# Rescheduling of the modulation-vector groups: from the down-projection stages to the gate/up stages of the feed-forward blocks

A Trainium2 kernel in raw Bass, reviewed for correctness before it was run.

## The reference

~~~python
import math
import jax
import jax.numpy as jnp
from jax import lax
import numpy as np
D_MODEL = 1024
BATCH = 1
SEQ = 512
DEPTH = 2
GRID_W = 64
CTX_LEN = 256
F32 = jnp.float32
EPS = 1e-6
NEG = -1e30
N_MOD = 9
FFN_RESIDUAL = 0.5
D_FF = 256 * math.ceil(8 * D_MODEL / 3 / 256)
HEAD_DIM = 64
A_Q_HEADS = D_MODEL // (2 * HEAD_DIM)
A_KV_HEADS = max(1, A_Q_HEADS // 4)
WINDOW = 128
BLOCK = 128
ROPE_BASE = 10000.0
R_DIM = 64
R_HEADS = D_MODEL // (2 * R_DIM)
R_CHUNK = 128
R_MIN_EXP = 5.0
A_Q_W = A_Q_HEADS * HEAD_DIM
A_KV_W = A_KV_HEADS * HEAD_DIM
R_W = R_HEADS * R_DIM
Q_WIDTHS = (A_Q_W, R_W, R_W)
KV_WIDTHS = (A_KV_W, A_KV_W, R_W, R_W)
Q_SIDE = sum(Q_WIDTHS)
IN_W = Q_SIDE + sum(KV_WIDTHS)
MIX_W = A_Q_W + R_W
HY_EMB = 33
HY_ORDER = 64
HY_SHORT = 3
HY_MAX_DECAY = math.log(1e-2) / 0.3
HY_MIN_DECAY = math.log(1e-2) / 1.5
N_EVEN = (DEPTH + 1) // 2
N_ODD = DEPTH // 2
kernel_name = 'hybrid_swa_retention_hyena_prefix_dit'
def rmsnorm(x, g):
    xf = x.astype(F32)
    y = xf * lax.rsqrt(jnp.mean(xf * xf, -1, keepdims=True) + EPS)
    return (y * g.astype(F32)).astype(x.dtype)
def adaln_in(x, g, m, i):
    return rmsnorm(x, g) * (1.0 + m[:, :, 3 * i + 1]) + m[:, :, 3 * i]
def adaln_out(x, y, g, m, i, w):
    return x + w * m[:, :, 3 * i + 2] * rmsnorm(y, g)
def swiglu(h, w_gate, w_up, w_down):
    return (jax.nn.silu(h @ w_gate) * (h @ w_up)) @ w_down
def macaron_half(s, m, i, g_pre, g_post, w_gate, w_up, w_down):
    h = adaln_in(s, g_pre, m, i)
    return adaln_out(s, swiglu(h, w_gate, w_up, w_down), g_post, m, i, FFN_RESIDUAL)
def split_cols(z, widths):
    idx = np.cumsum(widths)[:-1].tolist()
    return jnp.split(z, idx, axis=-1)
def heads(a, d):
    return a.reshape(a.shape[0], a.shape[1], -1, d)
def axial_rope(L):
    n_rows = L // GRID_W
    row = jnp.repeat(jnp.arange(n_rows, dtype=F32), GRID_W)
    col = jnp.tile(jnp.arange(GRID_W, dtype=F32), n_rows)
    nf = HEAD_DIM // 4
    inv = ROPE_BASE ** (-jnp.arange(nf, dtype=F32) / nf)
    ang = jnp.concatenate([row[:, None] * inv, col[:, None] * inv], -1)
    return jnp.cos(ang), jnp.sin(ang)
def line_rope(L, d):
    inv = ROPE_BASE ** (-jnp.linspace(0.0, 1.0, d // 2, dtype=F32))
    ang = jnp.arange(L, dtype=F32)[:, None] * inv
    return jnp.cos(ang), jnp.sin(ang)
def apply_rope(x, cos, sin):
    half = x.shape[-1] // 2
    x1, x2 = x[..., :half], x[..., half:]
    c, s = cos[None, :, None], sin[None, :, None]
    return jnp.concatenate([x1 * c - x2 * s, x1 * s + x2 * c], -1).astype(x.dtype)
def window_attention(q, k, v, kc, vc, sink):
    Bn, L, Hq, dh = q.shape
    G = k.shape[2]
    R = Hq // G
    nb = L // BLOCK
    T = BLOCK
    qb = q.reshape(Bn, nb, T, G, R, dh)
    pad = ((0, 0), (T, T), (0, 0), (0, 0))
    kp = jnp.pad(k, pad).reshape(Bn, nb + 2, T, G, dh)
    vp = jnp.pad(v, pad).reshape(Bn, nb + 2, T, G, dh)
    kb = jnp.concatenate([kp[:, :-2], kp[:, 1:-1], kp[:, 2:]], axis=2)
    vb = jnp.concatenate([vp[:, :-2], vp[:, 1:-1], vp[:, 2:]], axis=2)
    qi = jnp.arange(T)[:, None]
    kj = jnp.arange(3 * T)[None, :]
    kpos = jnp.arange(nb)[:, None, None] * T - T + kj
    valid = (jnp.abs(kj - T - qi) <= WINDOW)[None] & (kpos >= 0) & (kpos < L)
    scale = HEAD_DIM ** -0.5
    s_loc = jnp.einsum('bnqgrd,bnkgd->bngrqk', qb, kb).astype(F32) * scale
    s_loc = jnp.where(valid[None, :, None, None], s_loc, NEG)
    s_ctx = jnp.einsum('bnqgrd,bcgd->bngrqc', qb, kc).astype(F32) * scale
    s_sink = jnp.broadcast_to(sink.astype(F32).reshape(G, R)[None, None, :, :, None, None],
                              s_loc.shape[:-1] + (1,))
    p = jax.nn.softmax(jnp.concatenate([s_loc, s_ctx, s_sink], -1), axis=-1).astype(v.dtype)
    o = (jnp.einsum('bngrqk,bnkgd->bnqgrd', p[..., :3 * T], vb)
         + jnp.einsum('bngrqc,bcgd->bnqgrd', p[..., 3 * T:-1], vc))
    return o.reshape(Bn, L, Hq * dh)
def context_attention(qc, kc, vc, sink):
    Bn, C, Hq, dh = qc.shape
    G = kc.shape[2]
    R = Hq // G
    qg = qc.reshape(Bn, C, G, R, dh)
    s = jnp.einsum('bqgrd,bkgd->bgrqk', qg, kc).astype(F32) * HEAD_DIM ** -0.5
    s_sink = jnp.broadcast_to(sink.astype(F32).reshape(G, R)[None, :, :, None, None], s.shape[:-1] + (1,))
    p = jax.nn.softmax(jnp.concatenate([s, s_sink], -1), axis=-1)[..., :-1].astype(vc.dtype)
    return jnp.einsum('bgrqk,bkgd->bqgrd', p, vc).reshape(Bn, C, Hq * dh)
def retention_chunks(q, k, v, log_g, s0):
    Bn, L, H, _ = q.shape
    dv = v.shape[-1]
    n = L // R_CHUNK
    T = R_CHUNK
    idx = jnp.arange(T, dtype=F32)
    diff = idx[:, None] - idx[None, :]
    d_in = jnp.where(diff[None] >= 0, jnp.exp(jnp.maximum(diff, 0.0)[None] * log_g[:, None, None]), 0.0)
    d_q = jnp.exp((idx + 1.0)[None, :] * log_g[:, None])
    d_k = jnp.exp((T - 1.0 - idx)[None, :] * log_g[:, None])
    d_c = jnp.exp(T * log_g)
    def to_chunks(a):
        return a.astype(F32).reshape(Bn, n, T, H, -1).transpose(1, 0, 3, 2, 4)
    def step(S, inp):
        qi, ki, vi = inp
        att = jnp.einsum('bhtd,bhsd->bhts', qi, ki) * d_in
        o = (jnp.einsum('bhts,bhse->bhte', att, vi)
             + jnp.einsum('bhtd,bhde->bhte', qi, S) * d_q[None, :, :, None])
        S = S * d_c[None, :, None, None] + jnp.einsum('bhsd,bhse->bhde', ki * d_k[None, :, :, None], vi)
        return S, o
    S, o = lax.scan(step, s0, (to_chunks(q), to_chunks(k), to_chunks(v)))
    return o.transpose(1, 0, 3, 2, 4).reshape(Bn, L, H, dv), S
def retention_final_state(k, v, log_g):
    L = k.shape[1]
    w = jnp.exp((L - 1.0 - jnp.arange(L, dtype=F32))[:, None] * log_g[None, :])
    return jnp.einsum('bthd,bthe,th->bhde', k.astype(F32), v.astype(F32), w)
def retention_out(o, g):
    o = o * lax.rsqrt(jnp.mean(o * o, -1, keepdims=True) + EPS)
    return o.reshape(o.shape[0], o.shape[1], -1).astype(g.dtype) * jax.nn.silu(g)
def even_mixer(h, hc, w_in, sink, decay_logit, w_out, rope_a, rope_r, ctx_full):
    lg_f = jax.nn.log_sigmoid(decay_logit[0].astype(F32))
    lg_b = jax.nn.log_sigmoid(decay_logit[1].astype(F32))
    z = h @ w_in
    aq, rq, rg = split_cols(z[..., :Q_SIDE], Q_WIDTHS)
    ak, av, rk, rv = split_cols(z[..., Q_SIDE:], KV_WIDTHS)
    aq = apply_rope(heads(aq, HEAD_DIM), *rope_a)
    ak = apply_rope(heads(ak, HEAD_DIM), *rope_a)
    av = heads(av, HEAD_DIM)
    rq = apply_rope(heads(rq, R_DIM), *rope_r)
    rk = apply_rope(heads(rk, R_DIM), *rope_r) * R_DIM ** -0.5
    rv = heads(rv, R_DIM)
    if ctx_full:
        zc = hc @ w_in
        aqc, rqc, rgc = split_cols(zc[..., :Q_SIDE], Q_WIDTHS)
        akc, avc, rkc, rvc = split_cols(zc[..., Q_SIDE:], KV_WIDTHS)
    else:
        akc, avc, rkc, rvc = split_cols(hc @ w_in[:, Q_SIDE:], KV_WIDTHS)
    akc, avc = heads(akc, HEAD_DIM), heads(avc, HEAD_DIM)
    rkc, rvc = heads(rkc, R_DIM) * R_DIM ** -0.5, heads(rvc, R_DIM)
    if ctx_full:
        aqc, rqc = heads(aqc, HEAD_DIM), heads(rqc, R_DIM)
        zero = jnp.zeros((hc.shape[0], R_HEADS, R_DIM, R_DIM), F32)
        oc_f, s_f = retention_chunks(rqc, rkc, rvc, lg_f, zero)
        oc_b, s_b = retention_chunks(rqc[:, ::-1], rkc[:, ::-1], rvc[:, ::-1], lg_b, zero)
        yc = jnp.concatenate([context_attention(aqc, akc, avc, sink),
                              retention_out(oc_f + oc_b[:, ::-1], rgc)], -1) @ w_out
    else:
        s_f = retention_final_state(rkc, rvc, lg_f)
        s_b = retention_final_state(rkc[:, ::-1], rvc[:, ::-1], lg_b)
        yc = None
    o_f, _ = retention_chunks(rq, rk, rv, lg_f, s_f)
    o_b, _ = retention_chunks(rq[:, ::-1], rk[:, ::-1], rv[:, ::-1], lg_b, s_b)
    a = window_attention(aq, ak, av, akc, avc, sink)
    y = jnp.concatenate([a, retention_out(o_f + o_b[:, ::-1], rg)], -1) @ w_out
    return y, yc
def hyena_filter(L, f0, fb0, f1, fb1, f2, fb2, f3, freq):
    t = jnp.linspace(0.0, 1.0, L, dtype=F32)[:, None]
    bands = (HY_EMB - 1) // 2
    w = 2.0 * math.pi * jnp.arange(L, dtype=F32)[:, None] / L
    f = jnp.linspace(1e-4, bands - 1, bands, dtype=F32)[None]
    z = jnp.concatenate([t, jnp.cos(f * w), -jnp.sin(f * w)], -1)
    fr = freq.astype(F32)
    a = jnp.sin(fr * (z @ f0.astype(F32) + fb0.astype(F32)))
    a = jnp.sin(fr * (a @ f1.astype(F32) + fb1.astype(F32)))
    a = jnp.sin(fr * (a @ f2.astype(F32) + fb2.astype(F32)))
    k = (a @ f3.astype(F32)).reshape(L, 2, D_MODEL)
    deltas = jnp.abs(jnp.linspace(HY_MIN_DECAY, HY_MAX_DECAY, D_MODEL, dtype=F32))
    k = k * jnp.exp(-t * deltas)[:, None, :]
    return k[:, 0], k[:, 1]
def bidir_fftconv(u, k_f, k_b, bias):
    L = u.shape[1]
    k = jnp.concatenate([k_f, jnp.zeros_like(k_f[:1]), k_b[:0:-1]], 0)
    uf = jnp.fft.rfft(u.astype(F32), n=2 * L, axis=1)
    kf = jnp.fft.rfft(k, n=2 * L, axis=0)
    y = jnp.fft.irfft(uf * kf[None], n=2 * L, axis=1)[:, :L]
    return (y + u.astype(F32) * bias.astype(F32)).astype(u.dtype)
def short_conv(z, w, b):
    L = z.shape[1]
    half = HY_SHORT // 2
    zp = jnp.pad(z, ((0, 0), (half, half), (0, 0)))
    return sum(zp[:, i:i + L] * w[i] for i in range(HY_SHORT)) + b
def hyena_mixer(h, w_in, b_in, w_sh, b_sh, f0, fb0, f1, fb1, f2, fb2, f3, freq, bias, w_out):
    L = h.shape[1]
    z = short_conv(h @ w_in + b_in, w_sh, b_sh)
    x0, x1, v = jnp.split(z, 3, axis=-1)
    k_f, k_b = hyena_filter(L, f0, fb0, f1, fb1, f2, fb2, f3, freq)
    y = x0 * bidir_fftconv(v * x1, k_f, k_b, bias)
    return y @ w_out
def setup_inputs(seed: int = 0) -> dict:
    key = jax.random.key(seed)
    ks = iter(jax.random.split(key, 32))
    D = D_MODEL
    def nrm(shape, s):
        return jax.random.normal(next(ks), shape, F32) * s
    expo = jnp.arange(R_HEADS, dtype=F32) + R_MIN_EXP
    decay0 = jnp.log(2.0 ** expo - 1.0)
    return {
        'x': nrm((BATCH, SEQ, D), 1.0),
        'c': nrm((BATCH, D), 1.0),
        'ctx': nrm((BATCH, CTX_LEN, D), 1.0),
        'c_ctx': nrm((D,), 1.0),
        'w_mod': nrm((DEPTH, D, N_MOD * D), 0.5 * D ** -0.5),
        'b_mod': nrm((DEPTH, N_MOD * D), 0.02),
        'norm_pre': 1.0 + nrm((DEPTH, 3, D), 0.02),
        'norm_post': 1.0 + nrm((DEPTH, 3, D), 0.02),
        'ffn_gate': nrm((DEPTH, 2, D, D_FF), D ** -0.5),
        'ffn_up': nrm((DEPTH, 2, D, D_FF), D ** -0.5),
        'ffn_down': nrm((DEPTH, 2, D_FF, D), D_FF ** -0.5),
        'mix_w_in': nrm((N_EVEN, D, IN_W), D ** -0.5),
        'attn_sink': nrm((N_EVEN, A_Q_HEADS), 0.5),
        'ret_decay': decay0 + nrm((N_EVEN, 2, R_HEADS), 0.1),
        'mix_w_out': nrm((N_EVEN, MIX_W, D), MIX_W ** -0.5),
        'hy_w_in': nrm((N_ODD, D, 3 * D), D ** -0.5),
        'hy_b_in': nrm((N_ODD, 3 * D), 0.02),
        'hy_short_w': nrm((N_ODD, HY_SHORT, 3 * D), HY_SHORT ** -0.5),
        'hy_short_b': nrm((N_ODD, 3 * D), 0.02),
        'hy_f0': nrm((N_ODD, HY_EMB, HY_ORDER), HY_EMB ** -0.5),
        'hy_fb0': nrm((N_ODD, HY_ORDER), 0.1),
        'hy_f1': nrm((N_ODD, HY_ORDER, HY_ORDER), HY_ORDER ** -0.5),
        'hy_fb1': nrm((N_ODD, HY_ORDER), 0.1),
        'hy_f2': nrm((N_ODD, HY_ORDER, HY_ORDER), HY_ORDER ** -0.5),
        'hy_fb2': nrm((N_ODD, HY_ORDER), 0.1),
        'hy_f3': nrm((N_ODD, HY_ORDER, 2 * D), 0.05 * HY_ORDER ** -0.5),
        'hy_freq': 1.0 + nrm((N_ODD, HY_ORDER), 0.02),
        'hy_bias': nrm((N_ODD, D), 1.0),
        'hy_w_out': nrm((N_ODD, D, D), D ** -0.5),
    }
def reference(x, c, ctx, c_ctx, w_mod, b_mod, norm_pre, norm_post, ffn_gate, ffn_up, ffn_down,
              mix_w_in, attn_sink, ret_decay, mix_w_out, hy_w_in, hy_b_in, hy_short_w, hy_short_b,
              hy_f0, hy_fb0, hy_f1, hy_fb1, hy_f2, hy_fb2, hy_f3, hy_freq, hy_bias, hy_w_out):
    Bn, L, D = x.shape
    rope_a = axial_rope(L)
    rope_r = line_rope(L, R_DIM)
    sc = jax.nn.silu(c)
    scc = jax.nn.silu(c_ctx)[None]
    last_reader = DEPTH - 1 if (DEPTH - 1) % 2 == 0 else DEPTH - 2
    for l in range(DEPTH):
        ctx_live = l <= last_reader
        ctx_full = l < last_reader
        m = (sc @ w_mod[l] + b_mod[l]).reshape(Bn, 1, N_MOD, D)
        mc = (scc @ w_mod[l] + b_mod[l]).reshape(1, 1, N_MOD, D)
        x = macaron_half(x, m, 0, norm_pre[l, 0], norm_post[l, 0], ffn_gate[l, 0], ffn_up[l, 0], ffn_down[l, 0])
        if ctx_live:
            ctx = macaron_half(ctx, mc, 0, norm_pre[l, 0], norm_post[l, 0],
                               ffn_gate[l, 0], ffn_up[l, 0], ffn_down[l, 0])
        h = adaln_in(x, norm_pre[l, 1], m, 1)
        hc = adaln_in(ctx, norm_pre[l, 1], mc, 1) if ctx_live else None
        if l % 2 == 0:
            e = l // 2
            y, yc = even_mixer(h, hc, mix_w_in[e], attn_sink[e], ret_decay[e], mix_w_out[e],
                               rope_a, rope_r, ctx_full)
        else:
            o = l // 2
            hp = (hy_w_in[o], hy_b_in[o], hy_short_w[o], hy_short_b[o], hy_f0[o], hy_fb0[o], hy_f1[o],
                  hy_fb1[o], hy_f2[o], hy_fb2[o], hy_f3[o], hy_freq[o], hy_bias[o], hy_w_out[o])
            y = hyena_mixer(h, *hp)
            yc = hyena_mixer(hc, *hp) if ctx_full else None
        x = adaln_out(x, y, norm_post[l, 1], m, 1, 1.0)
        x = macaron_half(x, m, 2, norm_pre[l, 2], norm_post[l, 2], ffn_gate[l, 1], ffn_up[l, 1], ffn_down[l, 1])
        if ctx_full:
            ctx = adaln_out(ctx, yc, norm_post[l, 1], mc, 1, 1.0)
            ctx = macaron_half(ctx, mc, 2, norm_pre[l, 2], norm_post[l, 2],
                               ffn_gate[l, 1], ffn_up[l, 1], ffn_down[l, 1])
    return x
_drawn_inputs = setup_inputs
def setup_inputs(seed=0):
    import zlib
    import numpy as np
    out = dict(_drawn_inputs(seed))
    spreads = {}
    factors = {'norm_pre': 3.172,
     'norm_post': 5.307,
     'attn_sink': 64.0,
     'hy_b_in': 6.024,
     'hy_short_b': 5.597,
     'hy_fb0': 4.56,
     'hy_fb1': 4.791,
     'hy_fb2': 2.941,
     'hy_freq': 8.0}
    for name, (base, spread) in spreads.items():
        noise = np.random.default_rng([zlib.crc32(name.encode()), seed]).standard_normal(out[name].shape)
        drawn = base * np.exp(spread * noise) if base else spread * noise
        out[name] = jnp.asarray(drawn.astype(out[name].dtype))
    for name, factor in factors.items():
        out[name] = (out[name] * factor).astype(out[name].dtype)
    return out
~~~

## The kernel before

This version passed the check below.

Parts that the change does not touch are left out, as marked.

~~~python
from contextlib import ExitStack
import math
import numpy as np
import concourse.bass as bass
from concourse import mybir
F32 = mybir.dt.float32
F32R = mybir.dt.float32r
ALU = mybir.AluOpType
ACT = mybir.ActivationFunctionType
AX = mybir.AxisListType
P = 128
D = 1024
KT = D // P
SEQ = 512
CTX = 256
ALL = SEQ + CTX
D_FF = 2816
FT = D_FF // P
HALF_TILES = (12, 10)
HEAD = 64
HEADS = 8
EPS = 1e-6
NEG = -1e30
QK_SCALE = HEAD ** -0.5
RING = 4
BANKS = 4
IN_TILES = 22
MASK_W = 3 * P
HB = 256
POS_TILES = 8
HID = 64
EMB = 33
PAIRS = 8
PARTS = 12
NMOD = 9
SHIFT, SCALE, GATE = range(3)
MODS_FOR = {(0, 0, SCALE): 2, (0, 0, GATE): 12, (0, 1, SCALE): 12, (0, 1, GATE): 12, (0, 2, SCALE): 12, (0, 2, GATE): 12,
            (1, 0, SCALE): 17, (1, 0, GATE): 21, (1, 1, SCALE): 21, (1, 1, GATE): 21, (1, 2, SCALE): 21, (1, 2, GATE): 21}
AK, AV, AQ, RV, RK, RQ, RG = [12], [13], [0, 1, 2, 3], [18, 19, 20, 21], [14, 15, 16, 17], [4, 5, 6, 7], [8, 9, 10, 11]
FIRST = RQ[:3] + RG[:1] + AQ + AK + AV
ORDER = FIRST + RQ[3:] + RK + RV + RG[1:]
WITH_CTX = AK + AV + RV + RK
ROTATED = [t for t in FIRST if t in AK + AQ + RQ]
FIRST_CTX = FIRST.index(AK[0])
FIRST_SPLITS = [()] + [(n + 3,) for n in range(1, len(FIRST) - 1)] + [()]
KEY_TILES = ALL // P
PAIRS_QK = HEADS // 2 * (SEQ // P)
CHUNKS = SEQ // P
def make_slots():
    slots = [("rot", [t], SEQ) for t in RQ[3:]]
    for (a, b), rows, ctx in ((RK[0:2], "rot", "keys"), (RK[2:4], "rot", "keys"), (RV[0:2], "val", "val_ctx"), (RV[2:4], "val", "val_ctx")):
        slots += [(rows, [a], SEQ), (ctx, [a, b], CTX), (rows, [b], SEQ)]
    return slots + [("gate", [t], SEQ) for t in RG[1:]]
SLOTS = make_slots()
LAST_SLOT = {t: s for s, (_, ts, _) in enumerate(SLOTS) for t in ts}
FIRST_SLOT = {t: s for s, (_, ts, _) in reversed(list(enumerate(SLOTS))) for t in ts}
SLOT_START = {s: t for t, s in FIRST_SLOT.items()}
PARTIAL = [s for s, (_, ts, _) in enumerate(SLOTS) if LAST_SLOT[ts[-1]] > s]
ROT_SLOTS = [s for s, (kind, _, _) in enumerate(SLOTS) if kind == "rot"]
VAL_SLOTS = [s for s, (kind, _, _) in enumerate(SLOTS) if kind in ("val", "val_ctx")]
COPY_SLOTS = [s for s, (kind, _, _) in enumerate(SLOTS) if kind != "rot"]
ALL_ROT, ALL_VAL = len(ROTATED) + len(ROT_SLOTS), 1 + len(VAL_SLOTS)
HC_DONE = len(PARTIAL)
TURN_AT = [5, 6, 7, 8, 10, 12, 14, 16]
FORWARD_AT = 17
CONV_PARTS = ((0, 0), (0, 1), (1, 0), (1, 1))
# ... lines 67 to 85 left out
class Stage:
    def __init__(self, src, blocks, cols, mods=None):
        self.src, self.blocks, self.cols, self.mods = src, blocks, cols, mods
        self.first = 0
        self.unrolled = False
        self.quad = False
        self.following = None
class Mods:
    def __init__(self, first, layer, v, steps, who=0, other=None):
        self.first, self.layer, self.v, self.steps, self.who, self.other = first, layer, v, steps, who, other or {}
    def at(self, i):
        if isinstance(i, int) and i in self.other:
            v, who = self.other[i]
            return v, who
        return self.v + i, self.who
def build(nc, io):
    stages = []
    def stage(name, src, blocks, cols, mods=None):
        s = Stage(src, blocks, cols, mods)
        s.first = stages[-1][1].first + stages[-1][1].blocks if stages else 0
        stages.append((name, s))
        return s
    ffns = []
    for which, half0, down0 in [(0, Mods(2, 0, 2, 6), Mods(8, 0, 2, 4, 1, {3: (8, 0)})), (0, None, None)]:
        ffns.append([stage("gu", io["gate_up"][which, 0:24], 24, 1024, half0),
                     stage("dn", io["down_a"][which], 16, 768, down0),
                     stage("gu", io["gate_up"][which, 24:44], 20, 1024),
                     stage("dn", io["down_b"][which], 16, 640)])
    for s in (ffns[0][3], ffns[1][0], ffns[1][3]):
        s.unrolled = True
    mix_in = stage("mix_in", io["mix_in"], IN_TILES, 1024)
    mix_out = stage("mix_out", io["mix_out"], KT, 1024)
    for which, (half0, half1, down0) in [(1, (None, Mods(12, 1, 0, 5), None)), (2, (None, None, Mods(17, 1, 5, 4)))]:
        ffns.append([stage("gu", io["gate_up"][which, 0:24], 24, 1024, half0),
                     stage("dn", io["down_a"][which], 16, 768, down0),
                     stage("gu", io["gate_up"][which, 24:44], 20, 1024, half1),
                     stage("dn", io["down_b"][which], 16, 640)])
    hy_in = stage("hy_in", io["hy_in"], 24, 1024)
    hy_out = stage("hy_out", io["hy_out"], KT, 1024)
    ffns.append([stage("gu", io["gate_up"][3, 0:24], 24, 1024),
                 stage("dn", io["down_a"][3], 16, 768),
                 stage("gu", io["gate_up"][3, 24:44], 20, 1024),
                 stage("dn", io["down_b"][3], 16, 640)])
    total_blocks = stages[-1][1].first + stages[-1][1].blocks
    for s, following in ((mix_out, ffns[2][0]), (ffns[2][3], ffns[3][0]), (ffns[3][3], hy_in), (hy_out, ffns[4][0])):
        s.following, following.quad = following, True
        s.unrolled = True
    def cols_of(b):
        return next(s.cols for _, s in stages if s.first <= b < s.first + s.blocks)
    with ExitStack() as ctx:
        def sb(name, shape, dt=F32):
            return ctx.enter_context(nc.sbuf_tensor(name, shape, dt))
        def sem(name):
            return ctx.enter_context(nc.semaphore(name))
        with ExitStack() as r:
            taper = r.enter_context(nc.sbuf_tensor("taper", [P, 4, 2, 512], F32))
            pos = r.enter_context(nc.sbuf_tensor("pos", [P, 512], F32))
            hid_w = r.enter_context(nc.sbuf_tensor("hid_w", [P, 3, P], F32))
            hid = r.enter_context(nc.sbuf_tensor("hid", [P, 512], F32))
            hid_arg_t = r.enter_context(nc.sbuf_tensor("hid_arg_t", [P, 512], F32))
            turns = r.enter_context(nc.sbuf_tensor("turns", [P, 512], F32))
            c_wide = r.enter_context(nc.sbuf_tensor("c_wide", [P, KT, 32], F32))
        with ExitStack() as r:
            h_hi = r.enter_context(nc.sbuf_tensor("h_hi", [P, KT, SEQ], F32R))
            h_lo = r.enter_context(nc.sbuf_tensor("h_lo", [P, KT, SEQ], F32R))
# ... lines 151 to 154 left out
        with ExitStack() as r:
            w_hi = r.enter_context(nc.sbuf_tensor("w_hi", [P, RING, 1024], F32R))
        spare_hi = sb("spare_hi", [P, RING, 1024])
        with ExitStack() as r:
            w_lo = r.enter_context(nc.sbuf_tensor("w_lo", [P, RING, 1024], F32R))
# ... lines 160 to 189 left out
        filt_dram = nc.dram_tensor("filt_dram", (2, P, 3, 4, 512), F32).ap()
# ... lines 191 to 196 left out
        def rb(name, shape, dt=F32):
            return scopes[-1].enter_context(nc.sbuf_tensor(name, shape, dt))
# ... lines 199 to 269 left out
        psum = ctx.enter_context(nc.psum_tensor("psum", [P, 8, 512], F32))
        DOWN_BANK, STAT, RBC, MODP, MODT = (4, 3), 4, 5, 6, 7
        SUM_W = 64
        def sums_in(bank, tiles, col=0):
            return psum[:, bank, col * SUM_W:(col + tiles) * SUM_W].rearrange("p (t w) -> p t w", w=SUM_W)[:, :, 0]
        CTX_STAT, CTX_RBC = 6, 7
# ... lines 276 to 306 left out
        BANK_TURN, BANK_OWN, BANK_CTX, BANK_PROBS, BANK_PV = 2, 3, 5, 6, 7
        BANK_ROWS, BANK_CHUNK, BANKS_STATE, BANK_OUT, BANK_NORM = 0, 3, (2, 5), 6, 7
# ... lines 309 to 372 left out
        LOADS = 6
        block = ctx.enter_context(nc.Block())
        @block.sync
        def _(sp):
# ... lines 377 to 399 left out
            def run_stage(s):
                first = s.first
                def step(i, last):
                    for j in range(4):
                        load_block(first + 4 * i + j, j, first, s.src[4 * i + j])
                    if s is ffns[0][0] and isinstance(i, int) and not last:
                        store_filter()
                if s.blocks % 4 == 0:
                    stepped(sp, s.blocks // 4, step)
                else:
                    for b in range(s.blocks):
                        load_block(first + b, b, first, s.src[b])
            for ss in ffns[0:2]:
                for s in ss:
                    run_stage(s)
            run_stage(mix_in)
            run_stage(mix_out)
            for ss in ffns[2:4]:
                for s in ss:
                    run_stage(s)
            run_stage(hy_in)
            sp.wait_ge(yf_ready, 8)
            run_stage(hy_out)
            for s in ffns[4]:
                run_stage(s)
            for d in range(KT):
# ... lines 426 to 429 left out
        def _(pe):
# ... lines 431 to 469 left out
            def filter_part(n):
# ... lines 471 to 480 left out
                ins.then_inc(part_sum, 1)
            def side_by_side(blocks):
                if blocks == 2:
                    return [(k, j) for k in range(KT) for j in range(2)]
                return ([(k, j) for k in range(KT) for j in range(4 if k < KT - 2 else 2)] +
                        [(k, j) for k in range(KT - 2, KT) for j in range(2, 4)])
            def quad_hi(b0, p0, h0):
                pe.wait_ge(h_hi_ready, h0 - KT + 1)
                for j in range(4):
                    out, slot = psum[:, (p0 + j) % 4, :], (b0 + j) % RING
                    pe.matmul(out, w_hi[:, slot, 0:P], h_hi[:, 0, :], start=True, stop=False)
                    pe.matmul(out, w_lo[:, slot, 0:P], h_hi[:, 0, :], start=False, stop=False)
            def gate_up(s, T, beside=lambda i: None, paired_done=lambda: None):
                b0, p0 = s.first, at["p"]
                h0 = at["h"]
                together = 4 if s.quad else 2
                def step(i, last):
                    paired = isinstance(i, int) and i == 0
                    if paired:
                        for j in range(together):
# ... lines 501 to 516 left out
                    for j in range(together if paired else 0, 4):
# ... lines 518 to 525 left out
                        if j == 2:
                            beside(i)
                stepped(pe, s.blocks // 4, step, s.unrolled)
                at["p"] += s.blocks
                at["f"] += s.blocks // 2
            def down(s, T, tiles, beside=lambda i: None, bank_of_sums=None):
                b0, p0, f0 = s.first, at["p"], at["f"] - tiles
                n0 = KT * at["norm"]
                per = tiles // 2
                def step(i, last):
                    for dd in range(2):
                        bank = DOWN_BANK[dd]
                        if dd or not isinstance(i, int) or i:
                            pe.wait_ge(result_read, BANKS + p0 + 2 * i + dd - 1)
                        for half in range(2):
# ... lines 541 to 549 left out
                            for t in range(per):
                                f = half * per + t
                                if dd == 0 and (f == 0 or f == tiles - 1):
                                    pe.wait_ge(act_ready, f0 + (tiles - 1 if f == 0 else tiles))
                                if s.following and last and j == 3 and t >= 3:
# ... lines 555 to 558 left out
                    beside(i)
                stepped(pe, s.blocks // 4, step, s.unrolled)
                at["p"] += s.blocks // 2
            def stat(src, T, first, last, bank, col=0):
                for t in range(T // P):
# ... lines 564 to 600 left out
            def norm_sums(T, own, bank=STAT):
                n = at["norm"]
                added = KT - own
                if added:
                    pe.wait_ge(square_used, KT * n + added)
                    ins = stat(sumsq, T, True, not own, bank)
                    if not own:
                        ins.then_inc(stat_ready, 1)
                for d in range(added, KT):
# ... lines 610 to 620 left out
            def ffn(ss, T):
                at["h"] += KT
                gate_up(ss[0], T)
                down(ss[1], T, HALF_TILES[0])
                gate_up(ss[2], T)
                down(ss[3], T, HALF_TILES[1])
                if ss[3].following:
# ... lines 628 to 631 left out
            def first_ffns():
                sx, sc = ffns[0:2]
                at["h"] += KT
                def ctx_norm(i):
# ... lines 636 to 639 left out
                    else:
                        norm_spread(CTX)
                gate_up(sx[0], SEQ, ctx_norm, lambda: pe.wait_ge(filt_ready, PARTS))
                down(sx[1], SEQ, HALF_TILES[0])
                keep_busy(8)
# ... lines 645 to 1021 left out
            fused_norm(hy_out)
            ffn(ffns[4], SEQ)
        @block.scalar
        def _(act):
# ... lines 1026 to 1039 left out
            def copy_odd(n):
# ... lines 1041 to 1043 left out
                act.activation(odd_part[:, n % 4, :], psum[:, 2 * (n % 2) + 1, :], ACT.Copy).then_inc(odd_ready, 1)
            def gate_up(s, T, beside=lambda i, j: None):
                b0, p0, f0 = s.first, at["p"], at["f"]
                def step(i, last):
                    for j in range(2):
                        if s.quad and isinstance(i, int) and i == 0:
                            ahead(s, i, 4 + j, last)
                        else:
# ... lines 1052 to 1059 left out
                        beside(i, j)
                stepped(act, s.blocks // 4, step, s.unrolled)
                at["p"] += s.blocks
                at["f"] += s.blocks // 2
            def warm_root():
                act.activation(warm[:, :], eps[:, :], ACT.Sqrt)
# ... lines 1066 to 1083 left out
            def down(s, T, final, beside=lambda i, j: None, gain=None, far=False):
                n0, p0 = KT * at["norm"], at["p"]
                def step(i, last):
                    for dd in range(2):
                        if not far or (i, dd) == (0, 0):
                            ahead(s, i, 2 * dd + 2, last)
                            ahead(s, i, 2 * dd + 3, last)
# ... lines 1091 to 1105 left out
                        if far and (i, dd) == (3, 1):
                            far_ahead(s, KT - 1)
                stepped(act, s.blocks // 4, step, s.unrolled)
                at["p"] += s.blocks // 2
            def square_x(src, T, base, tiles=range(KT)):
                n0 = KT * at["norm"]
                for d in tiles:
                    if base is not None:
                        act.wait_ge(x_ready, base + d + 1)
                    if n0 + d >= 2:
# ... lines 1116 to 1140 left out
            def first_ffns():
                sx, sc = ffns[0:2]
                def ctx_norm(i, j):
                    if isinstance(i, int) and (i, j) == (0, 1):
                        norm(CTX, True)
                def ctx_row(i, dd):
                    if isinstance(i, int) and (i, dd) == (0, 0):
                        act.wait_ge(c_ctx_row_loaded, 16)
                        act.activation(c_ctx_row, c_ctx_row, ACT.Silu).then_inc(c_ready, 1)
                gate_up(sx[0], SEQ, ctx_norm)
                down(sx[1], SEQ, False, ctx_row)
                gate_up(sx[2], SEQ)
                def ctx_in(i, dd):
                    if i == 0 and dd == 0:
# ... lines 1155 to 1159 left out
                def square_out(i, j):
                    d = 2 * i + j - 1
                    if 0 <= d < KT:
                        act.wait_ge(x_ready, d + 1)
                        act.activation(y[:, d, :], x[:, d, :], ACT.Square).then_inc(square_ready, 1)
                gate_up(sc[0], CTX, square_out)
                at["xr"] += KT
                norm(SEQ, True, CTX_STAT)
                down(sc[1], CTX, False)
                gate_up(sc[2], CTX)
                def x_in(i, dd):
                    if i == 0 and dd == 0:
# ... lines 1172 to 1175 left out
            def ffn(ss, T, layer, i, who):
                adaln_in(T, layer, i, who, h_hi)
                act.activation(warm[:, :], eps[:, :], ACT.Silu)
                gate_up(ss[0], T)
                def row_again(i, dd):
                    if ss is ffns[2] and isinstance(i, int) and (i, dd) == (0, 0):
                        act.wait_ge(c_row_again, 16)
                        act.activation(c_row[:], c_row[:], ACT.Silu).then_inc(c_ready, 1)
                down(ss[1], T, False, row_again)
                gate_up(ss[2], T)
                down(ss[3], T, True, gain=gain_out[:, layer, i, who, :])
                if ss[3].following:
# ... lines 1188 to 1430 left out
            fused_norm(mix_out)
            ffn(ffns[2], SEQ, 0, 2, 0)
            ffn(ffns[3], SEQ, 1, 0, 0)
            def hyena():
                adaln_in(SEQ, 1, 1, 0, h_hi)
# ... lines 1436 to 1483 left out
            fused_norm(hy_out)
            ffn(ffns[4], SEQ, 1, 2, 0)
        @block.vector
        def _(dve):
            at = {"p": 0, "f": 0, "norm": 0, "xr": 0, "pre": 0, "step": 0, "z": 3, "fused": 0}
            pending = None
            dve.memset(ones[:, :], 1.0).then_inc(zeroed, 1)
            dve.memset(eps[:, :], EPS).then_inc(zeroed, 1)
# ... lines 1492 to 1516 left out
            def mod_add(g, who, ks):
                row = c_ctx_row if who else c_row[:]
                if who:
                    dve.wait_ge(c_ready, 3)
                for k in ks:
                    dve.wait_ge(mod_landed[k % RING], 16 * (2 * g + k // RING + 1))
                    if k == 0 and (not isinstance(g, int) or g > 2):
                        dve.wait_ge(mod_ready, g)
                    src = mod_raw[:, k % RING, :]
                    dve.scalar_tensor_tensor(src, src, 1.0, row, ALU.mult, ALU.mult,
                                             accum_out=mod_cols[:, k:k + 1]).then_inc(mod_used, 1)
            def mod_keep(mods, i):
                v, who = mods.at(i)
                dve.wait_ge(mod_used, KT * (mods.first + i) + RING + KT)
                dve.tensor_tensor(mod[:, mods.layer, bass.ds(v, 1), who, :], mod_cols[:].rearrange("p (o k) -> p o k", o=1),
                                  b_mod[:, mods.layer, bass.ds(v, 1), :], ALU.add).then_inc(mod_ready, 1)
            def keep_before(s, i):
                nonlocal pending
                if not isinstance(i, int) or i:
                    if s.mods:
                        mod_keep(s.mods, i - 1)
                elif pending:
                    mod_keep(pending, pending.steps - 1)
                    pending = None
            def mods_of(s, i, j):
                if not j:
                    keep_before(s, i)
                if s.mods:
                    mod_add(s.mods.first + i, s.mods.at(i)[1], range(4 * j, 4 * j + 4))
            def make_taps(some):
                for n in some:
                    q, half = divmod(n, 2)
                    c, t = divmod(q, 4)
                    dve.wait_ge(taps_sum, n + 1)
                    dve.wait_ge(taper_landed[q % 4], 16 * (q // 4 + 1))
                    dve.tensor_tensor(taps[c][:, 4 * half + t, :], psum[:, 2 * (q % 2) + half, :], taper[:, q % 4, half, :],
                                      ALU.mult).then_inc(taps_ready, 1)
            def make_part(n):
                c, d, ri = n // 6, n // 2 % 3, n % 2
                dve.wait_ge(part_sum, n + 1)
                dve.wait_ge(odd_ready, n + 1)
                if c:
                    dve.wait_ge(filt_stored[d], 16)
                even, odd = psum[:, 2 * ri, :], odd_part[:, n % 4, :]
                dve.tensor_tensor(made[:, d, 2 * ri, :], even, odd, ALU.add)
                if ri == 0:
# ... lines 1563 to 1566 left out
            def gain_pre(layer, i):
                dve.wait_ge(mod_ready, MODS_FOR[layer, i, SCALE])
                for who in range(2 if (layer, i) < (0, 2) else 1):
                    ins = dve.scalar_tensor_tensor(gain_in[:, layer, i, who, :], mod[:, layer, 3 * i + SCALE, who, :], 1.0,
                                                   g_pre[:, layer, i, :], ALU.add, ALU.mult)
                ins.then_inc(dve_step, 1)
            def gain_post(layer, i, w):
                dve.wait_ge(mod_ready, MODS_FOR[layer, i, GATE])
                for who in range(2 if (layer, i) < (0, 1) else 1):
                    ins = dve.scalar_tensor_tensor(gain_out[:, layer, i, who, :], mod[:, layer, 3 * i + GATE, who, :], w,
                                                   g_post[:, layer, i, :], ALU.mult, ALU.mult)
                ins.then_inc(dve_step, 1)
# ... lines 1579 to 1594 left out
            def gate_up(s, T, beside=lambda i, j: None):
                nonlocal pending
                b0, p0, f0 = s.first, at["p"], at["f"]
                def step(i, last):
                    for j in range(2):
                        if s.quad and isinstance(i, int) and i == 0:
                            ahead(s, i, 4 + j, last)
                        else:
                            ahead(s, i, 2 * j + 2, last)
                            ahead(s, i, 2 * j + 3, last)
                        bank = (p0 + 2 * j + 1) % 4
                        dve.wait_ge(block_done, RING + b0 + 4 * i + 2 * j + 2)
                        dve.wait_ge(silu_ready, f0 + 2 * i + j + 1)
                        ins = dve.tensor_tensor(prod[:, j, 0:T], psum[:, bank, 0:T], silu[:, j, 0:T], ALU.mult)
                        ins.then_inc(result_read, 2)
                        dve.wait_ge(act_hi_ready, f0 + 2 * i + j + 1)
                        dve.wait_ge(result_read, BANKS + p0 + 4 * i + 2 * j + 2)
                        fl = bass.ds(2 * i + j, 1)
                        dve.tensor_tensor(act_lo[:, fl, 0:T], prod[:, j:j + 1, 0:T], act_hi[:, fl, 0:T].bitcast(F32),
                                          ALU.subtract).then_inc(act_ready, 1)
                        mods_of(s, i, j)
                        beside(i, j)
                stepped(dve, s.blocks // 4, step, s.unrolled)
                at["p"] += s.blocks
                at["f"] += s.blocks // 2
                pending = s.mods
            def add_square(n, T, d):
                dve.wait_ge(square_ready, n + 1)
                dve.wait_ge(square_used, n)
                if d == 0:
                    dve.tensor_copy(sumsq[:, 0:T], square[:, 0, 0:T]).then_inc(square_used, 1)
                    return
                dve.tensor_tensor(sumsq[:, 0:T], sumsq[:, 0:T], square[:, d % 2, 0:T], ALU.add).then_inc(square_used, 1)
            def gained(s, d, gain):
                sum2, sum3, cross, slots = gain_buffers(s)
                g0 = GAIN_OPS * at["fused"]
                dve.scalar_tensor_tensor(cross if d else sum2, y[:, d, :], gain[:, d:d + 1], x[:, d, :],
                                         ALU.mult, ALU.mult).then_inc(gain_sums, 1)
                if 0 < d < KT - 1:
                    dve.wait_ge(gained_ready, KT * at["fused"] + d + 1)
                    if d > 1:
                        dve.wait_ge(gain_sums, g0 + 3 * d - 2)
                    dve.tensor_tensor(sum3, sum3, slots[d % 2], ALU.add).then_inc(gain_sums, 1)
                    dve.wait_ge(gain_sums, g0 + 3 * d - 1)
# ... lines 1639 to 1684 left out
            def down(s, T, final, beside=lambda i, j: None, gain=None, middle=lambda: None, far=False):
                nonlocal pending
                b0, p0, n0 = s.first, at["p"], KT * at["norm"]
                if final and not far:
                    dve.memset(sumsq[:, 0:T], 0.0).then_inc(zeroed, 1)
                    at["z"] = at["z"] + 1
                    dve.wait_ge(zeroed, at["z"])
                def step(i, last):
                    for dd in range(2):
                        if not far or (i, dd) == (0, 0):
                            ahead(s, i, 2 * dd + 2, last)
                            ahead(s, i, 2 * dd + 3, last)
# ... lines 1697 to 1701 left out
                        src = psum[:, bank:bank + 1, 0:T]
                        if not final:
                            dve.tensor_copy(dst, src).then_inc(result_read, 1)
                        else:
# ... lines 1706 to 1708 left out
                            if far and (i, dd) != (3, 1):
                                far_ahead(s, n - n0)
                            if not far and not (last and dd):
                                dve.wait_ge(square_ready, n + 1)
                                dve.wait_ge(square_used, n)
                                dve.tensor_tensor(sumsq[:, 0:T], sumsq[:, 0:T], square[:, dd, 0:T],
                                                  ALU.add).then_inc(square_used, 1)
                            if s.following:
                                dve.wait_ge(result_read, BANKS + p0 + 2 * i + dd + 1)
                                gained(s, 2 * i + dd, gain)
                            if s.following and (i, dd) == (2, 0):
                                middle()
                        mods_of(s, i, dd)
                        beside(i, dd)
                        if far and (i, dd) == (3, 1):
                            far_ahead(s, KT - 1)
                stepped(dve, s.blocks // 4, step, s.unrolled)
                at["p"] += s.blocks // 2
                pending = s.mods
            def norm_root(T, wide=rinv_wide):
                n = at["norm"]
                nt = T // P
                dve.wait_ge(rms_ready, n + 1)
                dve.reciprocal(rinv[:, 0:nt], rms[:, 0:nt]).then_inc(rinv_ready, 1)
                dve.wait_ge(rinv_ready, n + 1)
                dve.tensor_copy(wide[:, 0:nt, :], rinv[:, 0:nt].unsqueeze(2).to_broadcast([P, nt, P])).then_inc(wide_ready, 1)
                at["norm"] += 1
            def norm(T):
                norm_root(T)
                dve.wait_ge(rbc_ready, at["norm"])
            def adaln_in(src, T, hi, lo, rinv_all=None, beside=lambda d: None):
                if rinv_all is None:
                    rinv_all = psum[:, RBC, 0:T]
                for d in range(KT + 1):
                    beside(d)
                    adaln_tile(src, T, hi, lo, rinv_all, d)
                at["pre"] += 1
# ... lines 1746 to 1783 left out
            def ffn(ss, T, layer, i, who, src, pre=None):
                gate_up(ss[0], T)
                down(ss[1], T, False)
                if ss is ffns[2]:
                    dve.wait_ge(c_ready, 4)
                gate_up(ss[2], T)
                if pre:
                    gains((layer, i, 0.5), None)
# ... lines 1792 to 1812 left out
            def first_ffns():
                sx, sc = ffns[0:2]
                dve.wait_ge(c_ready, 2)
                def ctx_norm(i, j):
                    if not isinstance(i, int):
                        return
                    if (i, j) == (0, 1):
                        norm_root(CTX)
                    elif i and j == 1:
                        dve.wait_ge(rbc_ready, 2)
                        seq(dve.tensor_copy(kept_ctx[:, :], psum[:, RBC, 0:CTX]))
                gate_up(sx[0], SEQ, ctx_norm)
                down(sx[1], SEQ, False)
                gate_up(sx[2], SEQ)
                def ctx_in(i, dd):
                    if i == 0 and dd == 0:
# ... lines 1829 to 1839 left out
                def x_out(i, j):
# ... lines 1841 to 1845 left out
                    if 1 <= d <= KT:
                        add_kept(n0 + d - 1, d - 1, SEQ, y[:, d - 1, :])
                gate_up(sc[0], CTX, x_out)
                at["xr"] += KT
                norm_root(SEQ)
                dve.tensor_tensor(kept_ms, rms[:, :], rms[:, :], ALU.mult).then_inc(ms_kept, 1)
                n2 = at["norm"]
                def keep_rinv(i, dd):
                    if isinstance(i, int) and i == 0 and dd == 1:
                        dve.wait_ge(rbc_ready, n2)
                        seq(dve.tensor_copy(kept_rinv, psum[:, RBC, :].rearrange("p (t c) -> p t c", t=2)))
                down(sc[1], CTX, False, keep_rinv)
                gate_up(sc[2], CTX)
                def x_in(i, dd):
                    if i == 0 and dd == 0:
# ... lines 1861 to 1943 left out
            def mixer_first():
# ... lines 1945 to 1975 left out
                for n, tile in enumerate(FIRST):
# ... lines 1977 to 2009 left out
                    beside(n)
                    if n and FIRST[n - 1] in ROTATED and tile not in AV:
                        rotate(FIRST[n - 1], ROTATED.index(FIRST[n - 1]))
                at["xr"] += KT
# ... lines 2014 to 2216 left out
            mixer_out(mix_out, 0)
            ffn(ffns[2], SEQ, 0, 2, 0, x, (1, 0))
            ffn(ffns[3], SEQ, 1, 0, 0, x, (1, 1))
            def hyena():
                def spectra_of(c, i, part):
# ... lines 2222 to 2273 left out
            mixer_out(hy_out, 1)
            ffn(ffns[4], SEQ, 1, 2, 0, x)
        @block.gpsimd
        def _(pool):
            def load_mod(g, layer, v, rows=True):
                for k in range(KT):
                    pool.wait_ge(mod_used, KT * g + k + 1)
                    src = io["w_rows"][layer, v, k] if rows else io["w_mod"][v, k]
                    pool.dma_start(mod_raw[:, k % RING, :], src).then_inc(mod_landed[k % RING], 16)
            def load_mods(g, layer, v0, v1, rows=True):
                with pool.Fori(v0, v1) as v:
                    load_mod(g - v0 + v, layer, v, rows)
            def swap(r0, r1):
                for r in range(r0, r1):
                    pool.wait_ge(z_copied, r + 1)
                    if r >= 2:
                        pool.wait_ge(roped, r - 1)
                    for part in range(4):
                        dst, src = slice(32 * part, 32 * part + 32), slice(32 * (part ^ 1), 32 * (part ^ 1) + 32)
                        pool.dma_start(square[dst, r % 2, :], full[src, r % 2, :]).then_inc(swap_landed[r % 2], 16)
            load_mods(0, 0, 0, 2, False)
            load_mods(2, 0, 2, 8)
            pool.wait_ge(rbc_ready, 2)
            pool.dma_start(c_ctx_row, io["c_rows"][1]).then_inc(c_ctx_row_loaded, 16)
            load_mods(8, 0, 2, 5)
            load_mod(11, 0, 8)
            pool.wait_ge(block_done, RING + mix_in.first)
            pool.wait_ge(mod_used, RING + 12 * KT)
            pool.dma_start(head_ones[:], io["head_ones"]).then_inc(ones_landed, 16)
            pool.dma_start(rope[:], io["rope"][:, 2:4]).then_inc(rope_landed, 16)
            pool.dma_start(mask[:], io["mask"]).then_inc(side_loaded, 16)
            pool.dma_start(ramps[:], io["ramps"]).then_inc(side_loaded, 16)
            swap(0, 3)
            pool.wait_ge(roped, 3)
            pool.dma_start(rope[:], io["rope"][:, 0:2]).then_inc(rope_landed, 16)
            swap(3, len(ROTATED))
            pool.wait_ge(roped, len(ROTATED))
            pool.dma_start(rope[:], io["rope"][:, 2:4]).then_inc(rope_landed, 16)
            swap(len(ROTATED), ALL_ROT)
            pool.wait_ge(oval_ready, HEADS // 2)
            pool.dma_start(c_row[:], io["c_rows"][0]).then_inc(c_row_again, 16)
            pool.wait_ge(x_ready, 24)
            load_mods(12, 1, 0, NMOD)
            pool.wait_ge(mod_used, RING + 21 * KT)
            pool.wait_ge(block_done, RING + hy_in.first)
# ... lines 2319 to 2332 left out
def constants():
# ... lines 2334 to 2345 left out
    for n, ang in enumerate((ang_a, ang_r)):
        rope[:, 2 * n] = np.tile(np.cos(ang).T, (4, 1))
        rope[:, 2 * n + 1] = np.tile(np.sin(ang).T, (4, 1)) * np.where(np.arange(P) % HEAD < half, -1.0, 1.0)[:, None]
# ... lines 2349 to 2360 left out
    L = SEQ
# ... lines 2362 to 2388 left out
def tiles(w):
    K, M = w.shape
# ... lines 2391 to 2393 left out
def layout(inp):
# ... lines 2395 to 2404 left out
    o["g_post"] = columns(a["norm_post"])
    gu, da, db = [], [], []
    for l in range(2):
        for j in range(2):
            pair = np.stack([tiles(a["ffn_gate"][l, j]), tiles(a["ffn_up"][l, j])], 1)
            gu.append(pair.reshape(2 * FT, P, D))
            down = a["ffn_down"][l, j].reshape(FT, P, KT, P).transpose(2, 1, 0, 3)
            n = HALF_TILES[0]
            for out, part, per in ((da, down[:, :, :n], n // 2), (db, down[:, :, n:], (FT - n) // 2)):
                out.append(part.reshape(KT, P, 2, per, P).transpose(0, 2, 1, 3, 4).reshape(2 * KT, P, per * P))
    o["gate_up"], o["down_a"], o["down_b"] = np.stack(gu), np.stack(da), np.stack(db)
    o["mix_in"] = tiles(a["mix_w_in"][0])[ORDER]
    o["mix_out"] = tiles(a["mix_w_out"][0])
# ... lines 2418 to 2431 left out
    o["hy_fb"] = np.tile(np.stack([a["hy_fb0"][0], a["hy_fb1"][0], a["hy_fb2"][0], a["hy_freq"][0]], -1), (2, 1))
    o.update(constants())
    return {k: np.ascontiguousarray(v) for k, v in o.items()}
def kernel(**inputs):
# ... lines 2436 to 2439 left out
    io = {k: nc.dram_tensor(f"in_{k}", v.shape, mybir.dt.from_np(v.dtype), kind="ExternalInput").ap()
          for k, v in arrays.items()}
    io["out"] = nc.dram_tensor("out", (P, KT, SEQ), F32, kind="ExternalOutput").ap()
# ... lines 2443 to 2447 left out
~~~

## The change

The vector engine computes the adaLN modulation vectors in its spare time beside the feed-forward stages. This version takes those groups out of the down stages and places them all beside gate/up stages, where a group's last addition can come one step before the stage ends. A `Mods` object may now have fewer steps than its stage, and the final step then only folds in the last group. The layer 0 context groups move to the second gate/up of the first block. The nine layer 1 groups are split four and five over two gate/up stages, with load order and `MODS_FOR` counts adjusted to match.

~~~diff
--- before.py
+++ after.py
@@ -34,9 +34,9 @@
 PARTS = 12
 NMOD = 9
 SHIFT, SCALE, GATE = range(3)
 MODS_FOR = {(0, 0, SCALE): 2, (0, 0, GATE): 12, (0, 1, SCALE): 12, (0, 1, GATE): 12, (0, 2, SCALE): 12, (0, 2, GATE): 12,
-            (1, 0, SCALE): 17, (1, 0, GATE): 21, (1, 1, SCALE): 21, (1, 1, GATE): 21, (1, 2, SCALE): 21, (1, 2, GATE): 21}
+            (1, 0, SCALE): 16, (1, 0, GATE): 21, (1, 1, SCALE): 21, (1, 1, GATE): 21, (1, 2, SCALE): 21, (1, 2, GATE): 21}
 AK, AV, AQ, RV, RK, RQ, RG = [12], [13], [0, 1, 2, 3], [18, 19, 20, 21], [14, 15, 16, 17], [4, 5, 6, 7], [8, 9, 10, 11]
 FIRST = RQ[:3] + RG[:1] + AQ + AK + AV
 ORDER = FIRST + RQ[3:] + RK + RV + RG[1:]
 WITH_CTX = AK + AV + RV + RK
@@ -105,20 +105,20 @@
         s.first = stages[-1][1].first + stages[-1][1].blocks if stages else 0
         stages.append((name, s))
         return s
     ffns = []
-    for which, half0, down0 in [(0, Mods(2, 0, 2, 6), Mods(8, 0, 2, 4, 1, {3: (8, 0)})), (0, None, None)]:
+    for which, half0, half1 in [(0, Mods(2, 0, 2, 6), Mods(8, 0, 1, 4, 1, {0: (8, 0)})), (0, None, None)]:
         ffns.append([stage("gu", io["gate_up"][which, 0:24], 24, 1024, half0),
-                     stage("dn", io["down_a"][which], 16, 768, down0),
-                     stage("gu", io["gate_up"][which, 24:44], 20, 1024),
+                     stage("dn", io["down_a"][which], 16, 768),
+                     stage("gu", io["gate_up"][which, 24:44], 20, 1024, half1),
                      stage("dn", io["down_b"][which], 16, 640)])
-    for s in (ffns[0][3], ffns[1][0], ffns[1][3]):
+    for s in (ffns[0][2], ffns[0][3], ffns[1][0], ffns[1][3]):
         s.unrolled = True
     mix_in = stage("mix_in", io["mix_in"], IN_TILES, 1024)
     mix_out = stage("mix_out", io["mix_out"], KT, 1024)
-    for which, (half0, half1, down0) in [(1, (None, Mods(12, 1, 0, 5), None)), (2, (None, None, Mods(17, 1, 5, 4)))]:
+    for which, half0, half1 in [(1, None, Mods(12, 1, 0, 4)), (2, Mods(16, 1, 4, 5), None)]:
         ffns.append([stage("gu", io["gate_up"][which, 0:24], 24, 1024, half0),
-                     stage("dn", io["down_a"][which], 16, 768, down0),
+                     stage("dn", io["down_a"][which], 16, 768),
                      stage("gu", io["gate_up"][which, 24:44], 20, 1024, half1),
                      stage("dn", io["down_b"][which], 16, 640)])
     hy_in = stage("hy_in", io["hy_in"], 24, 1024)
     hy_out = stage("hy_out", io["hy_out"], KT, 1024)
@@ -1532,17 +1532,17 @@
                                   b_mod[:, mods.layer, bass.ds(v, 1), :], ALU.add).then_inc(mod_ready, 1)
             def keep_before(s, i):
                 nonlocal pending
                 if not isinstance(i, int) or i:
-                    if s.mods:
+                    if s.mods and (not isinstance(i, int) or i <= s.mods.steps):
                         mod_keep(s.mods, i - 1)
                 elif pending:
                     mod_keep(pending, pending.steps - 1)
                     pending = None
             def mods_of(s, i, j):
                 if not j:
                     keep_before(s, i)
-                if s.mods:
+                if s.mods and (not isinstance(i, int) or i < s.mods.steps):
                     mod_add(s.mods.first + i, s.mods.at(i)[1], range(4 * j, 4 * j + 4))
             def make_taps(some):
                 for n in some:
                     q, half = divmod(n, 2)
@@ -1616,9 +1616,9 @@
                         beside(i, j)
                 stepped(dve, s.blocks // 4, step, s.unrolled)
                 at["p"] += s.blocks
                 at["f"] += s.blocks // 2
-                pending = s.mods
+                pending = s.mods if s.mods and s.mods.steps == s.blocks // 4 else None
             def add_square(n, T, d):
                 dve.wait_ge(square_ready, n + 1)
                 dve.wait_ge(square_used, n)
                 if d == 0:
@@ -1723,9 +1723,9 @@
                         if far and (i, dd) == (3, 1):
                             far_ahead(s, KT - 1)
                 stepped(dve, s.blocks // 4, step, s.unrolled)
                 at["p"] += s.blocks // 2
-                pending = s.mods
+                pending = None
             def norm_root(T, wide=rinv_wide):
                 n = at["norm"]
                 nt = T // P
                 dve.wait_ge(rms_ready, n + 1)
@@ -2294,10 +2294,10 @@
             load_mods(0, 0, 0, 2, False)
             load_mods(2, 0, 2, 8)
             pool.wait_ge(rbc_ready, 2)
             pool.dma_start(c_ctx_row, io["c_rows"][1]).then_inc(c_ctx_row_loaded, 16)
-            load_mods(8, 0, 2, 5)
-            load_mod(11, 0, 8)
+            load_mod(8, 0, 8)
+            load_mods(9, 0, 2, 5)
             pool.wait_ge(block_done, RING + mix_in.first)
             pool.wait_ge(mod_used, RING + 12 * KT)
             pool.dma_start(head_ones[:], io["head_ones"]).then_inc(ones_landed, 16)
             pool.dma_start(rope[:], io["rope"][:, 2:4]).then_inc(rope_landed, 16)
~~~

## The check

The check is the build for the chip, then a run in the instruction-level simulator with its race detector on. The run must end, and the outputs must be finite and agree with the reference within bounds. The ways it can end:

A. it passes
B. a data race: two accesses to the same memory (SBUF, PSUM or DRAM) that nothing orders, a PSUM bank conflict among them
C. a semaphore race: a wait that different increments can meet, or an increment or clear that is not ordered with a wait and can change what the wait sees
D. deadlock or hang: instructions wait on each other for ever, whether the build finds the cycle, the simulator stops, or the run times out
E. NaN or inf turns up in an output or on the way
F. wrong values: finite, but they differ from the reference by more than the check allows
G. a read of memory that was never written or still holds another tile's data, or an access out of bounds
H. the build refuses the kernel: no space, an operand or instruction that the hardware rules do not allow, or a check of the builder such as low-precision accumulation
I. the chip stops the program with an error

## The review, before the run

**Group numbers against loads (wrong values).** Layer 0: `Mods(8, 0, 1, 4, 1, {0: (8, 0)})` gives group 8 = v 8 with `c_row`, and groups 9, 10, 11 = v 2, 3, 4 with the context row. The pool issues `load_mod(8, 0, 8)`, then `load_mods(9, 0, 2, 5)`, where g = 9 - 2 + v = 9, 10, 11. These match. Layer 1: `Mods(12, 1, 0, 4)` covers v 0..3 as groups 12..15, and `Mods(16, 1, 4, 5)` covers v 4..8 as groups 16..20. `load_mods(12, 1, 0, NMOD)` gives the same pairs.

**Override at index 0.** `at(i)` honours `other` only for an int. In a loop, the trip i = 1 would keep index `i - 1` symbolically and store v 8 into v 1. `ffns[0][2]` is now in the unrolled list, so both the add and the keep see ints.

**Steps shorter than the stage.** The old override at step 3 of a four-step down implies that `stepped` peels the last step as an int, and tests such as `isinstance(i, int) and i == 0` imply the same of the first.
- `ffns[0][2]` has 5 unrolled steps: adds at 0..3, keeps at 1..4.
- `ffns[2][2]` has 5 steps: the loop covers 1..3, and step 4 keeps index 3 and adds nothing.
- `ffns[3][0]` has 6 steps: the loop covers 1..4, and step 5 keeps index 4.

No symbolic trip passes the bound. `pending` becomes None in all three. `ffns[0][0]` has 6 of 6 steps, so its group 7 is still kept at step 0 of the following down.

**`mod_ready` (deadlock).** It reaches 8 in `ffns[0][1]`, 12 at step 4 of `ffns[0][2]`, 16 at step 4 of `ffns[2][2]`, and 21 at step 5 of `ffns[3][0]`.
- Each first add waits for 8, 12 or 16, and each is already met.
- `gain_pre(1, 0)` belongs to `ffns[2]`, so 17 would now be unreachable there; the table says 16. Its scale is v 1, group 13.
- The visible 21-waits come with the gains of `ffns[3]`, after its second gate/up.
- The 12-waits cannot precede `gate_up(sx[2], SEQ)` in the visible code, since nothing stands between it and `down(sx[1], SEQ, False)`.

**`mod_raw`, `mod_cols`.** The pool's wait `KT * g + k + 1`, the add's `16 * (2 * g + k // RING + 1)` and the keep's `mod_used` wait all use the global group number, so they stay consistent. For group 11 the keep waits for 88 + 4 + 8 = 100 = RING + 96. `mod_cols` is rewritten only after `wait_ge(mod_ready, g)`. The explicit wait before the keep matters: the Trainium skill page "VectorE: DVE Perf Modes" says a same-engine read after write is not made safe by the drain.

**`c_ctx_row`: the place that deserves the least trust.** It is a view whose definition is not shown, and it is now read for longer. The pool's `wait_ge(rbc_ready, 2)` before its load suggests the scratch of `rinv_wide`. `silu` and `prod` are ruled out, because the load can already run during step 5, j = 1 of the first gate/up, which still writes them. If it is that scratch, its next writer is ACT in `down(sx[3])`, after PE has produced a down block. PE needs `act_ready` for all ten tiles. The tenth is signalled at step 4, j = 1, after the keep at j = 0 has waited for every group 11 read. That orders the reuse. The Silu of the row still precedes the reads through `dve.wait_ge(c_ready, 3)`.

**`c_row`.** For layer 1, `dve.wait_ge(c_ready, 4)` still precedes `gate_up(ss[2], T)` of `ffns[2]`. The row had to survive to `ffns[3][1]` before and now only to `ffns[3][0]`. The mixer loads that follow still wait for `RING + 12 * KT`.

**Unrolling.** PE, ACT and DVE all pass `s.unrolled`. SP stays looped, and its counts do not depend on it. `ffns[1][0]` already ran an unrolled gate/up. Neither ACT nor DVE has a `beside` in `gate_up(sx[2], SEQ)` that would repeat.

**Numerics, shapes, PSUM.** The same products and additions run in another order of groups; no bank, shape or dtype changes.

Chances: A 89%, B 4%, C 1%, D 3%, E 0.5%, F 1.5%, G 0.5%, H 0.4%, I 0.1%.

Forecast: A

## The result

The version passed the check. It also gave the right result on a Trainium2 chip.

## An earlier try

An earlier version of this change read memory that it had not written, or went out of bounds:

~~~text
RuntimeError: Attempt to read data for sbuf tensor mod (id: 23) accessed memory that's uninitialized
~~~

From that version to this one:

~~~diff
--- before.py
+++ after.py
@@ -105,19 +105,19 @@
         s.first = stages[-1][1].first + stages[-1][1].blocks if stages else 0
         stages.append((name, s))
         return s
     ffns = []
     for which, half0, half1 in [(0, Mods(2, 0, 2, 6), Mods(8, 0, 1, 4, 1, {0: (8, 0)})), (0, None, None)]:
         ffns.append([stage("gu", io["gate_up"][which, 0:24], 24, 1024, half0),
                      stage("dn", io["down_a"][which], 16, 768),
                      stage("gu", io["gate_up"][which, 24:44], 20, 1024, half1),
                      stage("dn", io["down_b"][which], 16, 640)])
-    for s in (ffns[0][3], ffns[1][0], ffns[1][3]):
+    for s in (ffns[0][2], ffns[0][3], ffns[1][0], ffns[1][3]):
         s.unrolled = True
     mix_in = stage("mix_in", io["mix_in"], IN_TILES, 1024)
     mix_out = stage("mix_out", io["mix_out"], KT, 1024)
     for which, half0, half1 in [(1, None, Mods(12, 1, 0, 4)), (2, Mods(16, 1, 4, 5), None)]:
         ffns.append([stage("gu", io["gate_up"][which, 0:24], 24, 1024, half0),
                      stage("dn", io["down_a"][which], 16, 768),
                      stage("gu", io["gate_up"][which, 24:44], 20, 1024, half1),
                      stage("dn", io["down_b"][which], 16, 640)])
     hy_in = stage("hy_in", io["hy_in"], 24, 1024)
~~~

## Which parts matter

Each of these was run through the same check:

- the change without its part at lines 38 to 38 (from `(1, 0, SCALE): 17, (1, 0, GATE): 21, (1, 1, SCALE): 21, (1, 1, GATE): `) of the kernel before: deadlocked ("DeadlockException: Deadlock detected! / simulate(): machine quiescent with 6 timeline(s) still parked — deadlock: /   core 0 I-13487: parked on SemWait { wait: SyncWait { sync_type: semaphore, id: 107, ant_name: Some("result_read"), wait_mode: sem_ge_imm, wait_value: Some(202), wait_reg: None }, receive_overhead_ns: 4 }")
- the change without its part at lines 109 to 114 (from `for which, half0, down0 in [(0, Mods(2, 0, 2, 6), Mods(8, 0, 2, 4, 1, `) of the kernel before: deadlocked ("DeadlockException: Deadlock detected! / simulate(): machine quiescent with 10 timeline(s) still parked — deadlock: /   core 0 I-11992: parked on SemWait { wait: SyncWait { sync_type: semaphore, id: 107, ant_name: Some("result_read"), wait_mode: sem_ge_imm, wait_value: Some(66), wait_reg: None }, receive_overhead_ns: 8 }")
- the change without its part at lines 118 to 1536 (from `for which, (half0, half1, down0) in [(1, (None, Mods(12, 1, 0, 5), Non`) of the kernel before: deadlocked ("DeadlockException: Deadlock detected! / simulate(): machine quiescent with 41 timeline(s) still parked — deadlock: /   core 0 I-13819: parked on SemWait { wait: SyncWait { sync_type: semaphore, id: 107, ant_name: Some("result_read"), wait_mode: sem_ge_imm, wait_value: Some(257), wait_reg: None }, receive_overhead_ns: 4 }")

## Why

**Layer 0, second gate/up.** `Mods(8, 0, 1, 4, 1, {0: (8, 0)})` overrides index 0. `at` honours the override only under `isinstance(i, int) and i in self.other`. The keep of index 0 runs at step 1 as `mod_keep(s.mods, i - 1)`, so step 1 must be a Python int. Adding `ffns[0][2]` to the unrolled tuple makes it one.

The earlier try lacked only that and died on an uninitialised read of `mod`. A symbolic step 1 falls back to `self.v + i` with `who` 1, so the sums of v 8 go to v 1 of the context column. Entry v 8, `who` 0 of layer 0 is then never written. `gain_post(0, 2, ...)` reads it, as `3 * i + GATE` is 8. The tool names the tensor but not the reading instruction. The body of `stepped` is left out, but the failure fits a looped step 1.

**Loads and groups.** `load_mod(8, 0, 8)` then `load_mods(9, 0, 2, 5)` deliver v 8, 2, 3, 4 as groups 8 to 11, which is what the `Mods` asks for. For layer 1, groups 12 to 15 and 16 to 20 match `load_mods(12, 1, 0, NMOD)`.

**`mod_ready`: 16, not 17.** Groups 12 to 15 are all kept by step 4 of `ffns[2][2]`, giving 16. In the vector engine's order, the `gain_pre(1, 0)` wait belongs to `ffns[2]`. The keep that raises the count to 17, group 16's, comes later, at step 1 of `ffns[3][0]`. With 17 left in the table, the engine waits for its own later instruction, and the run deadlocked. The scale it needs is v 1, group 13, so 16 suffices.

**No keep carried over from a down stage.** `down` now ends with `pending = None`, so a `Mods` with as many steps as its down stage loses its last keep.
- With the old layer 0 stage list, groups 8 to 10 are kept and group 11 is dropped, so the count stops at 11. The wait for 12 comes before any later keep in the same engine's order. That run deadlocked. The printed 66 is 4 + 60 + 2, the count after the first pair of `ffns[1][0]` has been read.
- With the old layer 1 list (that run also lacked the guard in `keep_before`), group 20 is dropped. The count stops at 20, nothing later raises it to 21, and the run deadlocked.

The two layer 1 messages fit the scalar engine's line `act.wait_ge(result_read, BANKS + p0 + 2 * i + dd + 1)` in the final `down`. Between `ffns[2][3]` and `ffns[3][3]`, `p0` grows by 60. Item 5 of the former (i = 2, dd = 1) and item 0 of the latter (i = 0, dd = 0) differ by 60 + 0 - 5 = 55, which is 257 - 202. The scalar engine would then be parked behind the stuck vector engine. The messages do not name the engine, so this is a fit and not proof.

**The new bounds.** The `mods_of` guard keeps step 4 of `ffns[0][2]` from adding group 12. The pool loads that group only after `pool.wait_ge(x_ready, 24)`, so without the guard the vector engine should hang (not run). The `pending` guard prevents a second keep of one group, which would push `mod_ready` one too high (not run).

**Not settled.** The definition of `c_ctx_row` is left out. The passing run shows no race on it, but no printed line proves the order. The `keep_before` guard changes nothing for a four-step `Mods` in a five-step stage. No run isolates it.

## On a chip

The version also gave the right result on a Trainium2 chip, so little is left open, though one correct run does not exclude a timing that the chip did not take. One fault to look for is a stale read of `mod_cols`. The skill page "VectorE: DVE Perf Modes" says the drain does not protect a same-engine read after write, and the code covers it with `dve.wait_ge(mod_used, KT * (mods.first + i) + RING + KT)`.

## The review in hindsight

The forecast of A was right. Three steps decided it, and the other runs bear each out.

On the override it said that in a loop "the trip i = 1 would keep index `i - 1` symbolically and store v 8 into v 1". The earlier try, which lacked only the unrolling, failed with an uninitialised read of `mod`.

On the table it said "17 would now be unreachable there; the table says 16". The run that kept 17 deadlocked.

It counted the keeps stage by stage to 8, 12, 16 and 21, and noted that `pending` is None after all three shortened stages. The two runs with an old stage list show what happens when the last group's keep is lost.

Its argument on `c_ctx_row` rests on a guess that the row lies in the scratch of `rinv_wide`. The review marked this as its least trusted place, and its definition is left out above. No real flaw shows in the rest.

## What to carry to other kernels

When work moves between stages, recount the semaphore at each waiter in the engine's own program order. A table value one too high made an engine wait for its own later instruction.
Check where the last element of each group is finished once the carry-over between stages changes; one dropped increment hung two of the runs above.
An override keyed on a Python int is silently lost in a looped trip, so check that every trip that consults it is unrolled or peeled, including the trip that uses `i - 1`.
